# A change to a kernel

A Trainium2 kernel in raw Bass. Each change is traced through the code before it is run; then its result is given, and at the end why.

## The inputs

From the reference program:

~~~python
D_MODEL = 1024
BATCH = 1
SEQ = 256
DEPTH = 2
GRID_W = 64
CTX_LEN = 256
N_MIXERS = 3
CHUNK = 64
EPS = 1e-6
ALPHA = (2 * DEPTH) ** 0.25
BETA = (8 * DEPTH) ** -0.25
M_INNER = 2 * D_MODEL
M_HEADS = 4
M_DV = M_INNER // M_HEADS
M_DQK = M_DV // 2
M_CONV = 3
A_HEADS = 8
A_QLORA = 384
A_KVLORA = 256
A_DNOPE = 128
A_DROPE = 64
A_DV = 128
ROPE_BASE = 10000.0
Q_BLOCK = 128
G_HEADS = 4
G_DK = D_MODEL // (2 * G_HEADS)
G_DV = D_MODEL // G_HEADS
G_RANK = 16
G_TAU = 16.0
FFN_DIM = 2816
FFN_CONV = 3
D_MIX = D_MODEL
N_MIXERS_2 = 4
GROUP_W = D_MIX // N_MIXERS_2
N_PARTS = 10
D_IN = N_PARTS * GROUP_W
CONV_A_K = 31
DIFF_HEADS = 4
DIFF_DQK = GROUP_W // (2 * DIFF_HEADS)
DIFF_DV = 2 * DIFF_DQK
ROPE_HALF = DIFF_DQK // 2
CHUNK_2 = 128
SG_GROUPS = 4
SG_DIM = GROUP_W // SG_GROUPS
CONV_D_K = 3
D_FF = 4 * D_MODEL
_drawn_inputs = setup_inputs
def setup_inputs(seed=0):
    out = dict(first_inputs(seed))
    for name, value in second_inputs(seed + 1).items():
        if name != "x":
            out[name + "_2"] = value
    return out
def setup_inputs(seed=0):
    import zlib
    import numpy as np
    out = dict(_drawn_inputs(seed))
    spreads = {}
    factors = {'ada_b': 3.916,
     'ffn_conv_b': 8.0,
     'm_conv_b': 6.625,
     'm_norm_g': 8.0,
     'a_w_dq': 8.0,
     'a_q_norm': 8.0,
     'a_w_uq': 8.0,
     'a_w_dkv': 4.399,
     'a_kv_norm': 8.0,
     'a_w_ukv': 3.143,
     'a_w_out': 4.073,
     'conv_a_b_2': 8.0,
     'ln_a_g_2': 7.239,
     'ln_a_b_2': 64.0,
     'lam_q1_2': 3.938,
     'lam_k1_2': 5.672,
     'lam_q2_2': 8.0,
     'lam_k2_2': 8.0,
     'subln_g_2': 7.194,
     'sg_ln_g_2': 7.737,
     'sg_ln_b_2': 64.0,
     'sg_b_2': 7.562,
     'norm2_g_2': 3.477}
    for name, (base, spread) in spreads.items():
        noise = np.random.default_rng([zlib.crc32(name.encode()), seed]).standard_normal(out[name].shape)
        drawn = base * np.exp(spread * noise) if base else spread * noise
        out[name] = jnp.asarray(drawn.astype(out[name].dtype))
    for name, factor in factors.items():
        out[name] = (out[name] * factor).astype(out[name].dtype)
    return out
~~~

## The kernel

This version passes the check below. Parts that the changes do not touch are left out, as marked.

~~~python
import math
from contextlib import ExitStack
import numpy as np
import concourse.bass as bass
from concourse import mybir
F32 = mybir.dt.float32
F32R = mybir.dt.float32r
ALU = mybir.AluOpType
ACT = mybir.ActivationFunctionType
AX_X = mybir.AxisListType.X
P = 128
D = 1024
DT = D // P
CTX = 256
T = 512
LAT = slice(CTX, T)
EPS = 1e-6
ALPHA = 4 ** 0.25
NH = 4
FFN_T = 22
# ... lines 21 to 23 left out
UNIT = 1024
# ... lines 25 to 30 left out
DIFF_SCALE = 32 ** -0.5
ADA_PACE = {"og": (1, 1), "up": (0, 1), "v": (1, 1), "qk": (1, 1), "mo": (1, 1), "f1": (0, 1), "z0": (0, 1), "z1": (0, 1),
# ... lines 33 to 51 left out
def plan():
# ... lines 53 to 106 left out
    for u, (ph, g, c, _, _) in enumerate(units):
        count, every = ADA_PACE.get(ph.name, ADA_PACE.get(ph.name[:2], (1, 2)))
        if u < RING or (u - ph.u0) % every or (todo and todo[0] >= 2 * ADA_LAYER and u < mout + 6):
            continue
        for _ in range(min(count, len(todo))):
# ... lines 112 to 121 left out
def dotted_before(name):
    return sum(u < LIN[name].u0 for u, _ in ADA_MACS)
BLOCK_MACS = sum(f < 2 * ADA_LAYER for _, f in ADA_MACS)
# ... lines 125 to 130 stand in the diff
        out[name] = at
        at += n
    return out, at
# ... lines 134 to 142 left out
def score_span(b):
    return (0, slice(b * CTX, (b + 1) * CTX)) if b < 2 else (b - 1, slice(0, T))
# ... lines 145 to 147 left out
def two_stacks(nc, A):
    with ExitStack() as ctx:
        def sb(name, shape, dt=F32, stack=ctx):
            return stack.enter_context(nc.sbuf_tensor(name, shape, dt))
        sems = {}
        def sem(name):
            if name not in sems:
                sems[name] = ctx.enter_context(nc.semaphore(name))
            return sems[name]
# ... lines 157 to 159 left out
        ada_ring = sb("ada_ring", [P, ADA_RING, D])
        ada_junk = sb("ada_junk", [P, D])
        crow = sb("crow", [P, 2, D])
        mod_dot = sb("mod_dot", [P, 2, 48, 2])
        ones = sb("ones", [P, P])
        ident = sb("ident", [P, P])
        vec1 = sb("vec1", [P, NV1])
# ... lines 167 to 172 stand in the diff
        xv = sb("xv", [P, 16 * T])
        X = xv[:, 0:8 * T].rearrange("p (t n) -> p t n", n=T)
        TMP = xv[:, 8 * T:16 * T].rearrange("p (t n) -> p t n", n=T)
        V = xv[:, :].rearrange("p (s e) -> p s e", e=4 * T)
        MEAN, RSTD = TMP[:, 6], TMP[:, 7]
# ... lines 178 to 215 left out
        with ExitStack() as st:
# ... lines 217 to 222 left out
            with ExitStack() as inner:
# ... lines 224 to 233 left out
                vm = sb("vm", [P, 4, D], F32, inner)
# ... lines 235 to 248 left out
        PS = ctx.enter_context(nc.psum_tensor("PS", [P, 8, T], F32))
# ... lines 250 to 257 left out
        def _(sp):
# ... lines 259 to 262 left out
            for i in (4, 0, 5, 1, 6, 2, 7, 3):
                dst = (xv[:] if i < 4 else qk[:].rearrange("p t n -> p (t n)"))[:, (i % 4) * 2 * UNIT:(i % 4 + 1) * 2 * UNIT]
                sp.dma_start(dst, A["ada0"][i]).then_inc(sem(f"ada0_in{i}"), 16)
# ... lines 266 to 282 left out
        def _(pool):
# ... lines 284 to 320 left out
            pool.dma_start(crow[:].rearrange("p v k -> p (v k)"), A["crow"][1:2, :].broadcast_to([P, 2 * D])).then_inc(sem("crow_in1"), 16)
# ... lines 322 to 330 left out
            for l in range(2):
                pool.wait_ge(sem("tile_done"), LIN[f"kv{l}"].t0)
                for name, dst, src in (("drope", drope, A["drope"]), ("drot", drot, A["drot"]), ("sgw", sgw, A["sgw"][l])):
                    pool.dma_start(dst[:], src).then_inc(sem("mix_in"), 16)
# ... lines 335 to 338 left out
            pool.dma_start(A["out"], X[:, :, LAT]).then_inc(sem("out_done"), 16)
        @block.tensor
        def _(pe):
# ... lines 342 to 397 left out
            def sum_squares(n, bank, cols, lhs, width):
                for i in range(n):
                    if i == 0:
                        if ncall[0] > 0:
                            pe.wait_ge(sem("var"), ncall[0])
# ... lines 403 to 405 left out
                    pe.matmul(PS[:, bank, cols], lhs, SQ(nsq[0] - 1)[:, 0:width], start=(i == 0), stop=(i == n - 1))\
                        .then_inc(sem("sq_used"), 1)
            def residual_product(name, hi, lo, full, mean, **more):
                r = rng(full)
                linear(name, hi, lo, **more)
                if mean:
                    nacc[0] += 7
                    pe.wait_ge(sem("tiles_added"), nacc[0])
                    pe.matmul(PS[:, 4, r], ones[:], MEAN[:, r], start=True, stop=True).then_inc(sem("xsum"), 1)
                    sum_squares(8, 5, r, ones[:], T if full else CTX)
                else:
                    pe.wait_ge(sem("var"), ncall[0])
                    ncall[0] += 1
                    nsq[0] += 8
                    pe.wait_ge(sem("sq_used"), nsq[0])
                    pe.matmul(PS[:, 5, r], ones[:], RSTD[:, r], start=True, stop=True).then_inc(sem("xsum"), 1)
# ... lines 422 to 478 left out
            def head_scores(h):
# ... lines 480 to 482 left out
                for b in range(4):
                    if h:
                        pe.wait_ge(sem("pv_used"), 4 * h - 4 + (1, 1, 2, 3)[b])
                    bank, cols = score_span(b)
# ... lines 487 to 490 left out
            def turn_weights(h):
                for b in range(4):
# ... lines 493 to 497 left out
                    for s in range(2 if b < 2 else 4):
                        bank, at = ((4, 5, 3, 3)[s], b * P if s < 2 else (s - 2) * CTX + (b - 2) * P)
# ... lines 500 to 595 left out
            for l in range(2):
# ... lines 597 to 603 left out
                def sum_two(first, what):
# ... lines 605 to 607 left out
                    mm.then_inc(sem("xsum"), 1)
# ... lines 609 to 650 left out
                pe.wait_ge(sem("var"), ncall[0])
# ... lines 652 to 662 left out
                def values(h):
# ... lines 664 to 666 left out
                    for c, nks in ([(slice(0, CTX), 2)] if full else []) + [(LAT, 4)]:
# ... lines 668 to 691 left out
        def _(act):
            nsplit, nsq, nsd, chain = [0], [0], [0], [0]
# ... lines 694 to 709 left out
                split_to(LIN[name].u0 + len(LIN[name].groups) * LIN[name].nch + LEAD)
            def square(ap, width):
                if nsq[0] >= 2:
# ... lines 713 to 723 stand in the diff
            for q in range(4):
                ins = act.activation(crow[:, q // 2, (q % 2) * T:(q % 2 + 1) * T], PS[:, q, :], ACT.Silu)
            ins.then_inc(sem("crow"), 1)
# ... lines 727 to 764 left out
            def q_or_k(i, t):
# ... lines 766 to 768 left out
                act.activation(qk[:, i, :], PS[:, t % BANKS, :], ACT.Copy, scale=1.0 if i < 8 else 1.0 / 16)\
                    .then_inc(sem("free_act"), 1)
                if i == 5:
                    act.wait_ge(sem("gate_neg"), 1)
                    act.activation(gates[:, 4:6, :], gates[:, 4:6, :], ACT.Exp).then_inc(sem("gate_exp"), 1)
                    act.wait_ge(sem("gate_exp"), 1)
                    act.activation(gates[:, 4:6, :], gates[:, 4:6, :], ACT.Ln, bias=1.0).then_inc(sem("gate_ln"), 1)
# ... lines 776 to 779 left out
                if i == 13:
                    act.wait_ge(sem("gcol_t"), 1)
                    act.activation(wgt[:, 3872:3904], PS[:, 4, 32:64], ACT.Exp, scale=-1.0).then_inc(sem("floor"), 1)
# ... lines 783 to 791 left out
            def decays(h):
                for i in range(8):
# ... lines 794 to 801 left out
                    act.activation(WD[:, d, lo + first:hi], PS[:, 4 + d, first:hi - lo], ACT.Exp, bias=mneg[:, d, b, h:h + 1])\
                        .then_inc(sem("expw"), 1)
            def head_squares(h):
# ... lines 805 to 810 left out
                act.activation(hrs, hrs, ACT.Sqrt).then_inc(sem("hsd"), 1)
            def head_norm(h):
                act.wait_ge(sem("hrs"), h + 1)
                for b in range(4):
                    act.activation(gated(h, b), gated(h, b), ACT.Identity, scale=hrs[:, b:b + 1]).then_inc(sem("hs_norm"), 1)
            def head_hi(h, banks):
                for e in range(4):
# ... lines 818 to 820 left out
                    act.activation(hs_hi(i), PS[:, banks[e], :], ACT.Identity, scale=vec1[:, g:g + 1]).then_inc(sem("hs_hi"), 1)
            og = LIN["og"]
            for h in range(NH):
# ... lines 824 to 831 left out
                for b in range(4):
                    lo, hi = w_span(b)
                    act.activation(WD[:, 0, lo:hi], WD[:, 0, lo:hi], ACT.Identity, scale=inv[:, 0, b:b + 1]).then_inc(sem("wscale"), 1)
# ... lines 835 to 848 left out
            only_split("mout")
            def ln_squares(full, n):
                r = rng(full)
# ... lines 852 to 858 stand in the diff
                for t in range(8):
                    act.wait_ge(sem("xn"), 8 * n + t + 1)
                    act.activation(X[:, t, r], X[:, t, r], ACT.Identity, bias=vec1[:, V1["ln_b"] + col + t:V1["ln_b"] + col + t + 1])\
                        .then_inc(sem("xb"), 1)
                    if n_h is not None and t:
                        hi_tile(n_h, t - 1, full)
                if n_h is not None:
                    hi_tile(n_h, 7, full)
            def hi_tile(n, t, full):
                r = rng(full)
                act.wait_ge(sem("h_made"), 8 * n + t + 1)
                act.activation(h_hi[:, t, r], TMP[:, t % 4, r], ACT.Copy).then_inc(sem("h_hi"), 1)
            def conv_ffn(tag, full):
                r = rng(full)
                for half in range(2):
                    ph = LIN[f"{tag}in{half}"]
                    split_to(ph.u0 + ph.nch + LEAD)
                    for f in range(11):
                        act.wait_ge(sem("free_dve"), ph.free0 + 2 * f + 1)
                        act.activation(TMP[:, 2 + f % 2, r], TMP[:, f % 2, r], ACT.Silu).then_inc(sem("sg"), 1)
                        split_to(ph.u0 + (f + 2) * ph.nch + LEAD)
                        act.wait_ge(sem("free_dve"), ph.free0 + 2 * f + 2)
                        act.activation(hid_hi[:, f, r], TMP[:, 4 + f % 2, r], ACT.Copy).then_inc(sem("hid_hi"), 1)
                    only_split(f"{tag}out{half}")
            def mlp(tag, full):
                r = rng(full)
                for half in range(2):
                    ph = LIN[f"{tag}in{half}"]
                    base = hid0[tag] + 16 * half
                    def hi(i):
                        act.wait_ge(sem("prod"), base - 44 + i + 1)
                        act.activation(hid_hi[:, i, r], TMP[:, 4 + i % 2, r], ACT.Copy).then_inc(sem("hid_hi"), 1)
                    def relu(i, t):
# ... lines 892 to 894 left out
                        act.activation(TMP[:, i % 2, r], PS[:, t % BANKS, r], ACT.Relu).then_inc(sem("free_act"), 1)
# ... lines 896 to 914 left out
                square(ckv[:, t, :], T)
            def c_hi(i):
                act.wait_ge(sem("c_made"), i + 1)
# ... lines 918 to 924 stand in the diff
            for t in range(3):
# ... lines 926 to 932 stand in the diff
            phase("uqn", copy_to(lambda i: qn[:, i, :], False))
            phase("uqr", copy_to(lambda i: qr[:, i, :], False))
            def att_copy(i):
# ... lines 936 to 938 left out
                dst = TMP[:, 2:4, :].rearrange("p a (b q) -> p (a b) q", q=CTX)[:, :, (i % 2) * P:(i % 2 + 1) * P]
                act.activation(dst, PS[:, 4 + i % 2, :].rearrange("p (s q) -> p s q", s=4), ACT.Copy)\
                    .then_inc(sem("att_pt"), 1)
            def o_hi(h):
                act.wait_ge(sem("att_o"), h + 1)
                act.activation(h_hi[:, h, LAT], PS[:, 2 + h % 2, 0:CTX], ACT.Copy).then_inc(sem("o_hi"), 1)
            only_split("uqr")
            for i in range(16):
                act.wait_ge(sem("att_nb"), i + 1)
                c = 8 * (i % 2)
                act.activation(TMP[:, i % 2, :], PS[:, i % 2, :], ACT.Exp, bias=small[:, 8 + c:9 + c], scale=MLA_SCALE,
                               accum_out=small[:, 9 + c:10 + c]).then_inc(sem("att_e"), 1)
# ... lines 951 to 960 left out
            def squares_behind(name, full):
                ph, r = LIN[name], rng(full)
                for g in range(5):
                    split_to(ph.u0 + min(g + 1, 4) * ph.nch + LEAD)
                    for t in (2 * g - 2, 2 * g - 1) if g else ():
                        act.wait_ge(sem("free_dve"), ph.free0 + t + 1)
# ... lines 967 to 973 stand in the diff
                        ins = act.activation(h_hi[:, t, c], TMP[:, t % 4, c], ACT.Identity,
                                             bias=mod[:, par, 8 * chunk + t, v:v + 1])
                    ins.then_inc(sem("h_hi"), 1)
            ny, item = [0], [16]
            for l in range(2):
# ... lines 979 to 989 left out
                def z_tile(i, t):
# ... lines 991 to 1002 left out
                            square(z[:, 12 + j, r], n)
                    if i == 10:
# ... lines 1005 to 1011 stand in the diff
                            b = V2["sg_ln_b_2"] + 2 * l + j
                            act.activation(z[:, 12 + j, r], z[:, 12 + j, r], ACT.Identity, bias=vec2[:, b:b + 1])\
# ... lines 1014 to 1030 left out
                def y_hi(j):
                    ny[0] += 1
                    act.wait_ge(sem("y_made"), ny[0] - 2 * l - (0 if j in (4, 5) else 2))
                    act.activation(h_hi[:, j, r], TMP[:, (ny[0] - 1) % 4, r], ACT.Copy).then_inc(sem("y_hi"), 1)
                for j in range(2):
                    act.wait_ge(sem("n2_xc"), 4 * l + 2 + j + 1)
# ... lines 1037 to 1043 stand in the diff
                    if ny[0] > 3:
                        act.wait_ge(sem("y_lo"), ny[0] - 3)
                    act.activation(TMP[:, ny[0] % 4, r], conv[:, j, r], ACT.Silu, bias=vec2[:, b:b + 1],
                                   scale=vec2[:, g:g + 1]).then_inc(sem("conv_y"), 1)
                    act.wait_ge(sem("conv_y"), 2 * l + j + 1)
                    ny[0] += 1
                    act.activation(h_hi[:, j, r], TMP[:, (ny[0] - 1) % 4, r], ACT.Copy).then_inc(sem("y_hi"), 1)
# ... lines 1051 to 1062 left out
                for i, (h, s) in enumerate(items):
# ... lines 1064 to 1066 left out
                    for j in range(2):
                        ins = act.activation(probs[:, i % 2, j, 0:nk], PS[:, 2 * (i % 2) + j, 0:nk], ACT.Exp,
                                             bias=small[:, c + j:c + j + 1], scale=DIFF_SCALE,
                                             accum_out=small[:, c + 2 + j:c + 3 + j])
# ... lines 1071 to 1075 left out
                            y_hi(6 + k - 3)
                probs_copy(len(items) - 1)
                item[0] += len(items)
# ... lines 1079 to 1095 stand in the diff
                    s, w = w_slot(u), A["units_width"][u]
                    dve.wait_ge(sem("w_hi"), u + 1)
                    dve.tensor_tensor(w_lo[:, s, 0:w], raw[:, s, 0:w], w_hi[:, s, 0:w].bitcast(F32), ALU.subtract)\
# ... lines 1099 to 1115 left out
            def chained():
                chain[0] += 1
                return chain[0]
            def phase(name, evacuate):
                ph = LIN[name]
                for g in range(len(ph.groups)):
                    split_to(ph.u0 + (g + 1) * ph.nch + LEAD)
                    for m in range(ph.tpg):
# ... lines 1124 to 1140 stand in the diff
                dve.tensor_scalar(MEAN[:, cols], PS[:, 4, cols], 1.0 / count, None, ALU.mult).then_inc(sem("dve_chain"), 1)
                dve.wait_ge(sem("dve_chain"), chained())
            def modulation(layer, lo, hi, nv=2, gains=()):
# ... lines 1144 to 1153 left out
                bias = vec[:, at + lo:at + hi].rearrange("p (m v) -> p m v", v=1).broadcast_to([P, hi - lo, nv])
                dve.tensor_tensor(mod[:, par, lo:hi, 0:nv], sums, bias, ALU.add).then_inc(sem("mod_read"), 1)
                nmod[0] += 1
                dve.wait_ge(sem("mod_read"), nmod[0])
                for chunk in (1, 4):
                    if lo <= 8 * chunk < hi:
                        scale = mod[:, par, 8 * chunk:8 * chunk + 8, 0:nv]
                        dve.tensor_scalar(scale, scale, 1.0, None, ALU.add).then_inc(sem("dve_chain"), 1)
                        dve.wait_ge(sem("dve_chain"), chained())
                        if gains:
                            g = gains[chunk // 3]
                            gain = vec2[:, g:g + 8].rearrange("p (m v) -> p m v", v=1).broadcast_to([P, 8, nv])
                            dve.tensor_tensor(scale, scale, gain, ALU.mult).then_inc(sem("dve_chain"), 1)
                            dve.wait_ge(sem("dve_chain"), chained())
# ... lines 1168 to 1188 left out
            for t in range(8):
                if t % 4 == 0:
                    dve.wait_ge(sem(f"x0_in{t // 4}"), 16)
                for c, v in halves(True):
                    ins = dve.tensor_scalar(MT[:, t, c], MT[:, t, c], scalar(0, 1, t, v), scalar(0, 0, t, v), ALU.mult, ALU.add)
# ... lines 1194 to 1202 left out
            def conv3(dst, src, taps, bias=None, last=None):
                d, s = segments(dst), segments(src)
                if bias is not None:
                    dve.tensor_scalar(dst, src, taps[1], bias, ALU.mult, ALU.add).then_inc(sem("dve_chain"), 1)
                    dve.wait_ge(sem("dve_chain"), chained())
                else:
                    dve.tensor_scalar(dst, src, taps[1], None, ALU.mult).then_inc(sem("dve_chain"), 1)
                    dve.wait_ge(sem("dve_chain"), chained())
                dve.scalar_tensor_tensor(out=d[:, :, 1:], in0=s[:, :, 0:CTX - 1], scalar=taps[0], in1=d[:, :, 1:],
                                         op0=ALU.mult, op1=ALU.add).then_inc(sem("dve_chain"), 1)
                dve.wait_ge(sem("dve_chain"), chained())
# ... lines 1214 to 1217 left out
                else:
                    ins.then_inc(sem("dve_chain"), 1)
                    dve.wait_ge(sem("dve_chain"), chained())
# ... lines 1221 to 1247 left out
            def forget_gates():
# ... lines 1249 to 1253 left out
                dve.tensor_scalar(gates[:, 4:6, :], gates[:, 2:4, :], -1.0, None, ALU.mult).then_inc(sem("dve_chain"), 1)
                dve.wait_ge(sem("dve_chain"), chained())
                dve.tensor_tensor(gates[:, 4:6, :], gates[:, 4:6, :], gates[:, 2:4, :], ALU.min).then_inc(sem("gate_neg"), 1)
            def gate_sums():
                dve.wait_ge(sem("gate_ln"), 1)
                dve.tensor_scalar(gates[:, 2:4, :], gates[:, 2:4, :], 0.0, None, ALU.min).then_inc(sem("dve_chain"), 1)
                dve.wait_ge(sem("dve_chain"), chained())
                dve.tensor_tensor(gates[:, 2:4, :], gates[:, 2:4, :], gates[:, 4:6, :], ALU.subtract)\
                    .then_inc(sem("dve_chain"), 1)
                dve.wait_ge(sem("dve_chain"), chained())
                def scan(dst, src, op, backward):
                    d, s = gates[:, dst, :], gates[:, src, :]
                    if not backward:
                        dve.tensor_tensor_scan(d, s, s, 0.0, op, ALU.bypass).then_inc(sem("dve_chain"), 1)
                        dve.wait_ge(sem("dve_chain"), chained())
                        return
                    dve.tensor_tensor_scan(d[:, 0:CTX][:, ::-1], s[:, 0:CTX][:, ::-1], s[:, 0:CTX][:, ::-1], 0.0, op, ALU.bypass)\
                        .then_inc(sem("dve_chain"), 1)
                    dve.wait_ge(sem("dve_chain"), chained())
                    dve.tensor_tensor_scan(d[:, LAT][:, ::-1], s[:, LAT][:, ::-1], s[:, LAT][:, ::-1], d[:, 0:1], op, ALU.bypass)\
                        .then_inc(sem("dve_chain"), 1)
                    dve.wait_ge(sem("dve_chain"), chained())
# ... lines 1276 to 1281 left out
                dve.tensor_tensor(gates[:, 4:6, :], gates[:, 4:6, :], gates[:, 2:4, :], ALU.add).then_inc(sem("gate_m"), 1)
# ... lines 1283 to 1300 left out
            def head_weights(h):
                for i in range(8):
# ... lines 1303 to 1305 left out
                    bank, cols = score_span(b)
# ... lines 1307 to 1314 left out
                    .then_inc(sem("dve_chain"), 1)
                dve.wait_ge(sem("dve_chain"), chained())
                dve.tensor_tensor(den, den, floor[:, :, :, h], ALU.max).then_inc(sem("dve_chain"), 1)
                dve.wait_ge(sem("dve_chain"), chained())
                dve.reciprocal(inv, den).then_inc(sem("inv"), 1)
                dve.wait_ge(sem("inv"), h + 1)
                for b in range(4):
# ... lines 1322 to 1324 left out
                    dve.scalar_tensor_tensor(out=WD[:, 0, lo + first:hi], in0=WD[:, 1, lo + first:hi], scalar=inv[:, 1, b:b + 1],
                                             in1=WD[:, 0, lo + first:hi], op0=ALU.mult, op1=ALU.add).then_inc(sem("wsum"), 1)
            def head_gated(h):
# ... lines 1328 to 1332 left out
                dve.tensor_scalar(hrs, hsq, 1.0 / T, EPS, ALU.mult, ALU.add).then_inc(sem("hvar"), 1)
                dve.wait_ge(sem("hsd"), h + 1)
                dve.reciprocal(hrs, hrs).then_inc(sem("hrs"), 1)
# ... lines 1336 to 1347 left out
            dve.tensor_scalar(X[:, :, :], X[:, :, :], ALPHA, None, ALU.mult).then_inc(sem("dve_chain"), 1)
            dve.wait_ge(sem("dve_chain"), chained())
            nacc = [0]
            def residual(name, full, par, chunk, adds=None):
                r = rng(full)
                sq0 = nsq_after[nvar[0]] - 8
                def add_tile(i):
# ... lines 1355 to 1357 left out
                    first = X[:, 0, r] if i == 1 else MEAN[:, r]
                    dve.tensor_tensor(MEAN[:, r], first, X[:, i, r], ALU.add).then_inc(sem("tiles_added"), 1)
                    nacc[0] += 1
                def add_square(i):
                    dve.wait_ge(sem("sq_made"), sq0 + i + 1)
                    if i > 1:
                        dve.wait_ge(sem("sq_used"), sq0 + i)
                    n = r.stop - r.start
                    first = SQ(sq0)[:, 0:n] if i == 1 else RSTD[:, r]
                    dve.tensor_tensor(RSTD[:, r], first, SQ(sq0 + i)[:, 0:n], ALU.add)\
                        .then_inc(sem("sq_used"), 2 if i == 1 else 1)
                def evacuate(i, t):
# ... lines 1370 to 1372 left out
                    for c, v in halves(full):
                        ins = dve.scalar_tensor_tensor(out=X[:, i, c], in0=PS[:, t % BANKS, c], scalar=scalar(par, chunk, i, v),
                                                       in1=X[:, i, c], op0=ALU.mult, op1=ALU.add)
# ... lines 1376 to 1385 left out
            def h_lo_tile(n, t, full):
                r = rng(full)
                dve.wait_ge(sem("h_hi"), 8 * n + t + 1)
                dve.tensor_tensor(h_lo[:, t, r], TMP[:, t % 4, r], h_hi[:, t, r].bitcast(F32), ALU.subtract)\
                    .then_inc(sem("h_lo"), 1)
            def layer_norm(n, full, gcol_at, n_h):
                r = rng(full)
# ... lines 1393 to 1399 stand in the diff
                    if n_h is not None and t > 1:
                        h_lo_tile(n_h, t - 2, full)
                if n_h is not None:
                    h_lo_tile(n_h, 6, full)
                    h_lo_tile(n_h, 7, full)
            def conv_ffn(tag, layer, full):
                r = rng(full)
                dve.wait_ge(sem("h_made"), 16 if full else 32)
                dve.tensor_scalar(X[:, :, r], X[:, :, r], ALPHA, None, ALU.mult).then_inc(sem("dve_chain"), 1)
                dve.wait_ge(sem("dve_chain"), chained())
                for half in range(2):
                    ph = LIN[f"{tag}in{half}"]
                    base = hid0[tag] + 11 * half
                    def lo(f):
                        dve.wait_ge(sem("hid_hi"), base + f + 1)
                        dve.tensor_tensor(hid_lo[:, f, r], TMP[:, 4 + f % 2, r], hid_hi[:, f, r].bitcast(F32), ALU.subtract)\
                            .then_inc(sem("hid_lo"), 1)
                    split_to(ph.u0 + ph.nch + LEAD)
                    for f in range(11):
# ... lines 1419 to 1421 left out
                        bias = col(vec1, V1["ffn_conv_b"] + layer * FFN_T + tile)
# ... lines 1423 to 1425 left out
                        conv3(TMP[:, f % 2, r], PS[:, t % BANKS, r], taps, bias, last="free_dve")
# ... lines 1427 to 1433 left out
                        dve.tensor_tensor(TMP[:, 4 + f % 2, r], TMP[:, 2 + f % 2, r], PS[:, (t + 1) % BANKS, r], ALU.mult)\
# ... lines 1435 to 1440 left out
            modulation(1, 16, 48, 1)
            layer_norm(1, True, 8, 2)
            dve.tensor_scalar(X[:, :, LAT], X[:, :, LAT], ALPHA, None, ALU.mult).then_inc(sem("dve_chain"), 1)
# ... lines 1444 to 1450 stand in the diff
                j = i if i < 2 else i - 2
                dve.tensor_tensor(dst[:, j, :], src[:, j, :], hi[:, j, :].bitcast(F32), ALU.subtract).then_inc(sem("c_lo"), 1)
            for t in range(2):
                dve.scalar_tensor_tensor(out=ckv[:, t, :], in0=ckv[:, t, :], scalar=col(vec1, V1["a_kv_norm"] + t),
                                         in1=RSTD, op0=ALU.mult, op1=ALU.mult).then_inc(sem("c_made"), 1)
            c_lo(0)
# ... lines 1457 to 1463 stand in the diff
            for i in (2, 3, 4):
                c_lo(i)
            for name in ("ukv", "uqn", "uqr"):
                only_split(name)
            def rotate(i, n, n0, ap, table, bank):
                dve.wait_ge(sem("rot"), n0 + min(i // 2 * 2 + 2, n))
                tmp = TMP[:, i, 0:CTX]
                dve.tensor_tensor(tmp, PS[:, bank + i // 2, (i % 2) * CTX:(i % 2 + 1) * CTX], table[:, 1, :], ALU.mult)
                dve.tensor_tensor(ap, ap, table[:, 0, :], ALU.mult).then_inc(sem("dve_chain"), 1)
                dve.wait_ge(sem("dve_chain"), chained())
                dve.tensor_tensor(ap, ap, tmp, ALU.add).then_inc(sem("roped"), 1)
            for i in range(5):
                rotate(i, 5, 0, kr[:, LAT] if i == 4 else qr[:, i, :], arope, 4)
            dve.wait_ge(sem("roped"), 5)
            def mla_probs(i):
                c = 8 * (i % 2)
                dve.wait_ge(sem("att_e"), i + 1)
                dve.reciprocal(small[:, 11 + c:12 + c], small[:, 9 + c:10 + c]).then_inc(sem("dve_chain"), 1)
                dve.wait_ge(sem("dve_chain"), chained())
                dve.tensor_scalar(scale_of(i, 0), ident[:], small[:, 11 + c:12 + c], None, ALU.mult)\
                    .then_inc(sem("att_p"), 1)
            def o_lo(h):
                dve.wait_ge(sem("o_hi"), h + 1)
                dve.tensor_tensor(h_lo[:, h, LAT], PS[:, 2 + h % 2, 0:CTX], h_hi[:, h, LAT].bitcast(F32), ALU.subtract)\
                    .then_inc(sem("o_lo"), 1)
            for i in range(16):
                c = 8 * (i % 2)
                dve.wait_ge(sem("att_s"), i + 1)
                dve.tensor_reduce(small[:, 10 + c:11 + c], PS[:, i % 2, :], AX_X, ALU.max).then_inc(sem("dve_chain"), 1)
                dve.wait_ge(sem("dve_chain"), chained())
                dve.tensor_scalar(small[:, 8 + c:9 + c], small[:, 10 + c:11 + c], -MLA_SCALE, None, ALU.mult)\
# ... lines 1495 to 1502 left out
            dve.wait_ge(sem("vec2_in"), 16)
            modulation(2, 0, 48, gains=(V2["norm1_g_2"], V2["norm2_g_2"]))
# ... lines 1505 to 1511 stand in the diff
                        ins = dve.scalar_tensor_tensor(out=h_lo[:, t, c], in0=TMP[:, t % 4, c], scalar=scalar(par, chunk, t, v),
                                                       in1=h_hi[:, t, c].bitcast(F32), op0=ALU.add, op1=ALU.subtract)
                    ins.then_inc(sem("h_lo"), 1)
                for t in range(8):
                    if t >= 4:
                        dve.wait_ge(sem("h_lo"), 8 * n_h + t - 3)
                    for c, v in halves(full):
                        ins = dve.scalar_tensor_tensor(out=TMP[:, t % 4, c], in0=X[:, t, c], scalar=scalar(par, chunk + 1, t, v),
                                                       in1=RSTD[:, c], op0=ALU.mult, op1=ALU.mult)
# ... lines 1521 to 1524 left out
            def mlp(tag, full, par):
                r = rng(full)
                for half in range(2):
                    name = f"{tag}in{half}"
                    base = hid0[tag] + 16 * half
                    def lo(i):
                        dve.wait_ge(sem("hid_hi"), base + i + 1)
                        dve.tensor_tensor(hid_lo[:, i, r], TMP[:, 4 + i % 2, r], hid_hi[:, i, r].bitcast(F32), ALU.subtract)\
                            .then_inc(sem("hid_lo"), 1)
                    def square_relu(i, t):
                        dve.wait_ge(sem("free_act"), LIN[name].free0 + i + 1)
                        dve.wait_ge(sem("hid_lo"), base + i - 1)
                        dve.tensor_tensor(TMP[:, 4 + i % 2, r], TMP[:, i % 2, r], TMP[:, i % 2, r], ALU.mult)\
# ... lines 1538 to 1544 left out
            for l in range(2):
# ... lines 1546 to 1556 left out
                seqs = slice(0, 2) if full else slice(1, 2)
                def gated_linear_unit():
                    dve.memset(glu[:].rearrange("p j s n -> p (j s n)"), 0.0).then_inc(sem("dve_chain"), 1)
                    dve.wait_ge(sem("dve_chain"), chained())
# ... lines 1561 to 1564 left out
                    ins.then_inc(sem("dve_chain"), 1)
                    dve.wait_ge(sem("dve_chain"), chained())
                def tap(k, j):
                    dst, src = segments(conv[:, j, r]), glu[:, j, seqs, k:k + CTX]
                    w = col(vec2, V2["conv_a_w_2"] + (31 * l + k) * 2 + j)
                    if k == 0:
                        ins = dve.tensor_scalar(dst, src, w, col(vec2, V2["conv_a_b_2"] + 2 * l + j), ALU.mult, ALU.add)
                    else:
                        dve.wait_ge(sem("tap"), 60 * l + 2 * k + j - 1)
                        ins = dve.scalar_tensor_tensor(out=dst, in0=src, scalar=w, in1=dst, op0=ALU.mult, op1=ALU.add)
# ... lines 1575 to 1577 left out
                for g in range(len(zp.groups)):
                    split_to(zp.u0 + (g + 1) * zp.nch + LEAD)
                    if g == 2:
                        gated_linear_unit()
                        a = 56 + 4 * l
                        dve.tensor_tensor(small[0:32, 48:50], small[0:32, a:a + 2], small[0:32, a + 2:a + 4], ALU.mult)\
                            .then_inc(sem("lam_prod"), 1)
                    if g == 4:
                        mean(CTX, r)
                        for j in range(2):
                            dve.tensor_tensor(z[:, 12 + j, r], z[:, 12 + j, r], MEAN[:, r], ALU.subtract)\
                                .then_inc(sem("n2_xc"), 1)
                    if g == 5:
                        dve.wait_ge(sem("lam_exp"), l + 1)
                        dve.tensor_tensor(small[:, 52:53], small[:, 51:52], small[:, 50:51], ALU.subtract)\
                            .then_inc(sem("dve_chain"), 1)
                        dve.wait_ge(sem("dve_chain"), chained())
                        dve.tensor_scalar(small[:, 53:54], small[:, 52:53], -lam_init, None, ALU.add).then_inc(sem("lam"), 1)
                        dve.tensor_scalar(small[:, 54:55], col(vec2, V2["subln_g_2"] + l), 1.0 - lam_init, None, ALU.mult)\
# ... lines 1597 to 1603 stand in the diff
                                                     op0=ALU.mult, op1=ALU.mult).then_inc(sem("sv_n"), 1)
                    if g >= 2:
                        for k, j in taps[:CONV_TAPS]:
# ... lines 1607 to 1611 left out
                for i in range(4):
                    rotate(i, 4, 5 + 4 * l, z[:, 4 + i, LAT], drope, 0)
                mean(CTX, r)
                for j in range(2):
                    dve.tensor_tensor(conv[:, j, r], conv[:, j, r], MEAN[:, r], ALU.subtract).then_inc(sem("n2_xc"), 1)
                def y_slot():
                    if ny[0] - 3 > 0:
                        dve.wait_ge(sem("y_lo"), ny[0] - 3)
                    ny[0] += 1
                    return TMP[:, (ny[0] - 1) % 4, r]
                def y_lo(j, at):
                    dve.wait_ge(sem("y_hi"), at)
                    dve.tensor_tensor(h_lo[:, j, r], TMP[:, (at - 1) % 4, r], h_hi[:, j, r].bitcast(F32), ALU.subtract)\
                        .then_inc(sem("y_lo"), 1)
                dve.wait_ge(sem("roped"), 5 + 4 * (l + 1))
                for j in range(2):
                    dve.wait_ge(sem("sg_mm"), 2 * l + j + 1)
                    dve.wait_ge(sem("gelu_u"), 2 * l + j + 1)
                    out = y_slot()
                    bias = sgb[:, j, :].rearrange("p (c q) -> p c q", c=1).broadcast_to([P, n // P, P])
                    dve.tensor_tensor(out.rearrange("p (c q) -> p c q", q=P), PS[:, 5 + j, r].rearrange("p (c q) -> p c q", q=P),
# ... lines 1633 to 1639 stand in the diff
                    y_lo(4 + j, 8 * l + 1 + j)
                    ny[0] += 1
                def short_conv(j):
                    out = y_slot()
                    dve.tensor_tensor(z[:, 16 + j, r], z[:, 16 + j, r], z[:, 18 + j, r], ALU.mult)\
                        .then_inc(sem("dve_chain"), 1)
                    dve.wait_ge(sem("dve_chain"), chained())
                    conv3(out, z[:, 16 + j, r], [col(vec2, V2["conv_d_w_2"] + (3 * l + k) * 2 + j) for k in range(3)])
                    dve.tensor_tensor(out, out, z[:, 14 + j, r], ALU.mult).then_inc(sem("y_made"), 1)
# ... lines 1649 to 1657 left out
                def probabilities(i):
# ... lines 1659 to 1661 left out
                    dve.reciprocal(small[:, c + 6:c + 8], small[:, c + 2:c + 4]).then_inc(sem("dve_chain"), 1)
                    dve.wait_ge(sem("dve_chain"), chained())
                    dve.tensor_tensor(small[:, c + 7:c + 8], small[:, c + 7:c + 8], small[:, 53:54], ALU.mult)\
                        .then_inc(sem("dve_chain"), 1)
                    dve.wait_ge(sem("dve_chain"), chained())
                    dve.tensor_scalar(scale_of(i, 0), ident[:], small[:, c + 6:c + 7], None, ALU.mult)
                    dve.tensor_scalar(scale_of(i, 1), ident[:], small[:, c + 7:c + 8], None, ALU.mult)\
                        .then_inc(sem("att_p"), 1)
                def out_tile(j):
                    dve.wait_ge(sem("att_o"), 8 + 4 * l + 2 * j + 2)
                    dve.tensor_copy(TMP[:, j, r], PS[:, 6, r]).then_inc(sem("ot"), 1)
                for i, (h, s) in enumerate(items):
                    nk, c = (CTX if s < 2 else T), 8 + 8 * (i % 2)
                    dve.wait_ge(sem("att_s"), base + i + 1)
                    for j in range(2):
                        ins = dve.tensor_reduce(small[:, c + 4 + j:c + 5 + j], PS[:, 2 * (i % 2) + j, 0:nk], AX_X, ALU.max)
                    ins.then_inc(sem("dve_chain"), 1)
                    dve.wait_ge(sem("dve_chain"), chained())
                    dve.tensor_scalar(small[:, c:c + 2], small[:, c + 4:c + 6], -DIFF_SCALE, None, ALU.mult).then_inc(sem("att_nb"), 1)
# ... lines 1681 to 1683 left out
                    if h == 2 and i == 2 * len(toks) + 1:
                        dve.wait_ge(sem("y_lo"), 8 * l + 6)
                        out_tile(0)
# ... lines 1687 to 1695 stand in the diff
                    y_lo(2 + j, 8 * l + 7 + j)
# ... lines 1697 to 1703 stand in the diff
def tiles_of(a):
    return np.ascontiguousarray(a.T.reshape(-1, P, a.shape[0]).transpose(1, 0, 2))
def columns_of(arrays, spec):
# ... lines 1707 to 1724 left out
def kernel(**inputs):
# ... lines 1726 to 1737 left out
    ada = np.concatenate([a[n][l].T.reshape(ADA_LAYER, P, D) for n in ("ada_w", "ada_w_2") for l in range(2)])
    shift, scale = a["ada_w"][0][:, :D], a["ada_w"][0][:, D:2 * D]
    ada0 = np.concatenate([part.reshape(4, 2, P, UNIT).transpose(0, 2, 1, 3).reshape(4, P, 2 * UNIT)
                           for part in (shift, scale.T)])
# ... lines 1742 to 1746 left out
    arrays = {
        "weights": weights,
        "ada": np.ascontiguousarray(ada[ADA0:]),
        "crow": np.ascontiguousarray(np.stack([np.concatenate([a["c" + s].reshape(D), a["c_ctx" + s].reshape(D)])
# ... lines 1751 to 1782 left out
~~~

## The check

Each version is built for the chip and then run in the instruction-level simulator with its race detector on. The run must end, and the outputs must be finite and agree with the reference within bounds. A version can fail by a data race, a semaphore race, a deadlock, NaN or inf, wrong values, a read of memory that it has not written, or a refusal by the build. The simulator fills memory that was never written with NaN and refuses most reads of bytes that still belong to an earlier tile.

## Change 1, to the kernel above

~~~diff
--- before.py
+++ after.py
@@ -125,6 +125,7 @@
 assert dotted_before("mout") + ADA0 >= ADA_LAYER and dotted_before("dkv") + ADA0 >= 2 * ADA_LAYER
 assert dotted_before("kv0") + ADA0 >= 3 * ADA_LAYER and dotted_before("kv1") == len(ADA_MACS)
 nsq_after = list(np.cumsum([8, 8, 2, 3, 8, 8] + [8, 2, 2, 1, 1, 8] * 2 + [8]).tolist())
+RMS_SUMS = {5: 7, 6: 8, 7: 11, 8: 12}
 def columns(spec):
     at, out = 0, {}
     for name, n in spec:
@@ -167,6 +168,7 @@
         cond = sb("cond", [P, 2, 8, 2])
         mod = sb("mod", [P, 2, 48, 2])
         small = sb("small", [P, 64])
+        eps = sb("eps", [P, 1])
         with ExitStack() as st:
             h0_hi = sb("h0_hi", [P, 8, T], F32R, st)
             h0_lo = sb("h0_lo", [P, 8, T], F32R, st)
@@ -713,11 +715,17 @@
                     act.wait_ge(sem("sq_used"), nsq[0] - 1)
                 act.activation(SQ(nsq[0])[:, 0:width], ap, ACT.Square).then_inc(sem("sq_made"), 1)
                 nsq[0] += 1
-            def root(ap):
+            def root(ap, bank, cols, count, xsum=None):
+                if xsum:
+                    act.wait_ge(sem("xsum"), xsum)
+                else:
+                    act.wait_ge(sem("sq_used"), nsq_after[nsd[0]])
                 nsd[0] += 1
+                act.activation(ap, PS[:, bank, cols], ACT.Ln, scale=1.0 / count, bias=eps[:]).then_inc(sem("var"), 1)
                 act.wait_ge(sem("var"), nsd[0])
-                act.activation(ap, ap, ACT.Sqrt).then_inc(sem("sd"), 1)
+                act.activation(ap, ap, ACT.Exp, scale=-0.5).then_inc(sem("rstd"), 1)
             act.wait_ge(sem("consts_in"), 96)
+            act.wait_ge(sem("eps"), 1)
             act.activation(cond[:].rearrange("p a b c -> p (a b c)"), cond[:].rearrange("p a b c -> p (a b c)"),
                            ACT.Silu).then_inc(sem("cond"), 1)
             act.wait_ge(sem("crow_mm"), 1)
@@ -852,7 +860,7 @@
                 for t in range(8):
                     act.wait_ge(sem("xc"), 8 * n + t + 1)
                     square(X[:, t, r], T if full else CTX)
-                root(RSTD[:, r])
+                root(RSTD[:, r], 5, r, D)
             def layer_norm(n, full, col, n_h):
                 ln_squares(full, n)
                 r = rng(full)
@@ -918,7 +926,7 @@
                 dst, src = (ckv_hi[:, i, :], ckv[:, i, :]) if i < 2 else (cq_hi[:, i - 2, :], cq[:, i - 2, :])
                 act.activation(dst, src, ACT.Copy).then_inc(sem("c_hi"), 1)
             phase("dkr", copy_to(lambda i: kr[:, :]))
-            root(RSTD)
+            root(RSTD, 5, slice(0, T), CTX)
             c_hi(0)
             c_hi(1)
             phase("dq", copy_to(lambda i: cq[:, i, :], False))
@@ -926,7 +934,7 @@
                 act.wait_ge(sem("free_act"), LIN["dq"].free0 + t + 1)
                 square(cq[:, t, :], CTX)
             phase("ukn", copy_to(lambda i: kn[:, i, :]))
-            root(MEAN[:, 0:CTX])
+            root(MEAN[:, 0:CTX], 5, slice(0, CTX), 3 * P)
             for i in (2, 3, 4):
                 c_hi(i)
             phase("ukv", copy_to(lambda i: vm[:, i % 4, (i // 4) * T:(i // 4 + 1) * T]))
@@ -967,7 +975,7 @@
                         square(X[:, t, r], T if full else CTX)
             def rms(n_h, full, chunk, par):
                 r = rng(full)
-                root(RSTD[:, r])
+                root(RSTD[:, r], 5, r, D, RMS_SUMS.get(n_h))
                 for t in range(8):
                     act.wait_ge(sem("h_made"), 8 * n_h + t + 1)
                     for i, (c, v) in enumerate(halves(full)):
@@ -1005,7 +1013,7 @@
                         act.wait_ge(sem("lam_mm"), l + 1)
                         act.activation(small[:, 50:52], PS[:, 6, 0:2], ACT.Exp).then_inc(sem("lam_exp"), 1)
                     if i == 12:
-                        root(RSTD[:, r])
+                        root(RSTD[:, r], 5, r, CTX)
                     if i == 13:
                         for j in range(2):
                             act.wait_ge(sem("sv_n"), 2 * l + j + 1)
@@ -1037,7 +1045,7 @@
                     square(conv[:, j, r], n)
                 for j in (4, 5):
                     y_hi(j)
-                root(RSTD[:, r])
+                root(RSTD[:, r], 5, r, CTX)
                 for j in range(2):
                     act.wait_ge(sem("conv_n"), 2 * l + j + 1)
                     g, b = V2["ln_a_g_2"] + 2 * l + j, V2["ln_a_b_2"] + 2 * l + j
@@ -1079,17 +1087,18 @@
                 for j in range(2):
                     act.wait_ge(sem("ot"), 2 * l + j + 1)
                     square(TMP[:, j, r], n)
-                    root(RSTD[:, r])
+                    root((RSTD, MEAN)[j][:, r], 5, r, 64)
                 for j in (2, 3):
                     y_hi(j)
                 squares_behind(f"wo{l}", full)
                 rms(5 + 2 * l, full, 3, l)
                 mlp(f"g{l}", full)
-            root(RSTD[:, LAT])
+            root(RSTD[:, LAT], 5, LAT, D, RMS_SUMS[8])
         @block.vector
         def _(dve):
             nstep = [0]
             nsplit, nvar, chain, nmean, ny, natt, nmod = [0], [0], [0], [0], [0], [0], [0]
+            dve.memset(eps[:], EPS).then_inc(sem("eps"), 1)
             def split_to(n):
                 while nsplit[0] < min(n, len(UNITS)):
                     u = nsplit[0]
@@ -1124,17 +1133,10 @@
                         evacuate(g * ph.tpg + m, ph.t0 + g * ph.tpg + m)
             def only_split(name):
                 split_to(LIN[name].u0 + len(LIN[name].groups) * LIN[name].nch + LEAD)
-            def rstd(bank, count, cols, dst, added=False):
+            def rstd(added=False):
                 nvar[0] += 1
-                if added:
-                    nmean[0] += 1
-                    dve.wait_ge(sem("xsum"), nmean[0])
-                else:
-                    dve.wait_ge(sem("sq_used"), nsq_after[nvar[0] - 1])
-                dve.tensor_scalar(dst, PS[:, bank, cols], 1.0 / count, EPS, ALU.mult, ALU.add).then_inc(sem("var"), 1)
-                dve.wait_ge(sem("sd"), nvar[0])
-                dve.reciprocal(dst, dst).then_inc(sem("dve_chain"), 1)
-                dve.wait_ge(sem("dve_chain"), chained())
+                nmean[0] += added
+                dve.wait_ge(sem("rstd"), nvar[0])
             def mean(count, cols):
                 nmean[0] += 1
                 dve.wait_ge(sem("xsum"), nmean[0])
@@ -1393,7 +1395,7 @@
                 mean(D, r)
                 for t in range(8):
                     dve.tensor_tensor(X[:, t, r], X[:, t, r], MEAN[:, r], ALU.subtract).then_inc(sem("xc"), 1)
-                rstd(5, D, r, RSTD[:, r])
+                rstd()
                 for t in range(8):
                     dve.scalar_tensor_tensor(out=X[:, t, r], in0=X[:, t, r], scalar=col(vec1, V1["ln_g"] + gcol_at + t),
                                              in1=RSTD[:, r], op0=ALU.mult, op1=ALU.mult).then_inc(sem("xn"), 1)
@@ -1444,7 +1446,7 @@
             dve.wait_ge(sem("dve_chain"), chained())
             only_split("dkv")
             only_split("dkr")
-            rstd(5, CTX, slice(0, T), RSTD)
+            rstd()
             def c_lo(i):
                 dve.wait_ge(sem("c_hi"), i + 1)
                 dst, src, hi = (ckv_lo, ckv, ckv_hi) if i < 2 else (cq_lo, cq, cq_hi)
@@ -1457,7 +1459,7 @@
             c_lo(1)
             only_split("dq")
             only_split("ukn")
-            rstd(5, 3 * P, slice(0, CTX), MEAN[:, 0:CTX])
+            rstd()
             for t in range(3):
                 dve.scalar_tensor_tensor(out=cq[:, t, :], in0=cq[:, t, :], scalar=col(vec1, V1["a_q_norm"] + t),
                                          in1=MEAN[:, 0:CTX], op0=ALU.mult, op1=ALU.mult).then_inc(sem("c_made"), 1)
@@ -1505,7 +1507,7 @@
             layer_norm(3, False, 24, None)
             def rms(n_h, full, par, chunk):
                 r = rng(full)
-                rstd(5, D, r, RSTD[:, r], added=n_h > 4)
+                rstd(n_h > 4)
                 def lo(t):
                     dve.wait_ge(sem("h_hi"), 8 * n_h + t + 1)
                     for c, v in halves(full):
@@ -1597,7 +1599,7 @@
                             .then_inc(sem("dve_chain"), 1)
                         dve.wait_ge(sem("dve_chain"), chained())
                     if g == 6:
-                        rstd(5, CTX, r, RSTD[:, r])
+                        rstd()
                         for j in range(2):
                             gain = col(vec2, V2["sg_ln_g_2"] + 2 * l + j)
                             dve.scalar_tensor_tensor(out=z[:, 12 + j, r], in0=z[:, 12 + j, r], scalar=gain, in1=RSTD[:, r],
@@ -1633,7 +1635,7 @@
                                       bias, ALU.add).then_inc(sem("sg_used"), 1)
                     dve.wait_ge(sem("sg_used"), 2 * l + j + 1)
                     dve.tensor_tensor(out, out, z[:, 10 + j, r], ALU.mult).then_inc(sem("y_made"), 1)
-                rstd(5, CTX, r, RSTD[:, r])
+                rstd()
                 for j in range(2):
                     dve.tensor_tensor(conv[:, j, r], conv[:, j, r], RSTD[:, r], ALU.mult).then_inc(sem("conv_n"), 1)
                 for j in range(2):
@@ -1687,9 +1689,9 @@
                 out_tile(1)
                 natt[0] += len(items)
                 for j in range(2):
-                    rstd(5, 64, r, RSTD[:, r])
+                    rstd()
                     out = y_slot()
-                    dve.scalar_tensor_tensor(out=out, in0=TMP[:, j, r], scalar=small[:, 54:55], in1=RSTD[:, r],
+                    dve.scalar_tensor_tensor(out=out, in0=TMP[:, j, r], scalar=small[:, 54:55], in1=(RSTD, MEAN)[j][:, r],
                                              op0=ALU.mult, op1=ALU.mult).then_inc(sem("y_made"), 1)
                     dve.wait_ge(sem("y_made"), 6 * l + 5 + j)
                 for j in range(2):
@@ -1697,7 +1699,7 @@
                 residual(f"wo{l}", full, l, 2, "squares")
                 rms(5 + 2 * l, full, l, 3)
                 mlp(f"g{l}", full, l)
-            rstd(5, D, LAT, RSTD[:, LAT], added=True)
+            rstd(True)
             for t in range(8):
                 dve.scalar_tensor_tensor(out=X[:, t, LAT], in0=X[:, t, LAT], scalar=col(vec2, V2["final_g_2"] + t),
                                          in1=RSTD[:, LAT], op0=ALU.mult, op1=ALU.mult).then_inc(sem("final"), 1)
~~~

### Trace

1. Hunks in order.
 - `RMS_SUMS = {5: 7, 6: 8, 7: 11, 8: 12}` is added.
 - An SBUF tensor `eps` [P, 1] is added.
 - ACT `root` gains bank, cols, count and xsum. It waits on `xsum` or `sq_used`, runs Ln from PSUM bank 5 (increments `var`), then Exp with scale -0.5 (increments `rstd`). ACT waits on `eps` once.
 - Root calls get their operands: layer norm (D), dkv (CTX), dq (384, into MEAN), `rms` (D, with RMS_SUMS), z at i == 12 (CTX), conv (CTX), attention (64, RSTD then MEAN), final (D, sum 12).
 - DVE memsets `eps`. `rstd` keeps only its counters and a wait on `rstd`.
 - DVE calls are shortened. The second attention output reads MEAN.

2. `eps`. `dve.memset(eps[:], EPS).then_inc(sem("eps"), 1)` is the first DVE instruction, and `act.wait_ge(sem("eps"), 1)` comes before every `root`. The [P, 1] fp32 bias is the kind of pointer operand ScalarE takes, and `1.0 / count` is an immediate scale. The tensor holds 4 bytes per partition. The full SBUF total cannot be formed. The written values are defined before the first Ln.

3. Arithmetic. The old result was 1/sqrt(s/count + EPS). The new one is exp(-0.5·ln(s/count + EPS)), which is the same function. The argument is positive because the sums are of squares. Counts match the old ones: 1024, 256, 384, 1024, 256, 256, 64, 1024. ScalarE may read PSUM and computes in fp32. The Trainium skill gives exp an error of up to 165 ULP, about 1e-5 relative, on a scale factor; the old path used the table Sqrt.

4. Do the `sq_used` thresholds agree? Old DVE code incremented `nvar` and then used `nsq_after[nvar[0] - 1]`. New ACT code uses `nsq_after[nsd[0]]` before its increment, so the index is the same. Call order on ACT is ln0, ln1, dkv, dq, ln2, ln3, then per layer rms, z, conv, att0, att1, rms, then final. That matches `[8, 8, 2, 3, 8, 8] + [8, 2, 2, 1, 1, 8] * 2 + [8]`. First thresholds are 8, 16, 18, 21; the last entry is replaced by xsum. DVE calls `rstd` in the same order, so `rstd` values 1 to 19 pair one to one.

5. Do the xsum numbers agree? Four layer norms call `mean`: 1 to 4. Layer 0 has `mean` at g == 4 (5) and for conv (6), wo0 gives 7 for `rms(5)`, and g0 gives 8 for the next `rms(6)`. Layer 1 has means 9 and 10, wo1 gives 11 for `rms(7)`, and g1 gives 12 for the end. The table holds exactly these; n_h = 4 yields None, matching `n_h > 4` being false. `nmean[0] += added` adds True as 1, so the later `mean` waits of 9 and 10 survive.

6. Removed waits on DVE: `xsum`, `sq_used`, `sd`, and the chain after reciprocal. DVE now waits for `rstd`, which ACT posts on Exp, after its own wait on `var`, after the sum. Any later DVE event therefore still implies the sum was read. The in-place Exp is separated from Ln by `act.wait_ge(sem("var"), nsd[0])`, so the same-engine read-after-write is guarded. The printed code no longer increments `sd`; left-out lines cannot be searched for another waiter.

7. PE side: does releasing bank 5 on `var` still hold? `pe.wait_ge(sem("var"), ncall[0])` precedes the next square sum, and `var` is now attached to the ACT instruction that reads the bank. It fires on completion of that read. PE reading RSTD for the squares path follows `pe.wait_ge(sem("sq_used"), nsq[0])`, fed by DVE adds that come after DVE's last `rstd` wait. Ln having finished without Exp is therefore never enough to admit PE to RSTD.

8. New hazard: ACT now overwrites RSTD without DVE program order. Is each old DVE reader done?
 - Layer norms: ACT waits `xc` up to 8n + 8 before `root`, and those DVE subtractions come after all earlier RSTD readers on the strictly FIFO engine. MEAN is not written here.
 - dkv: the last readers post `xn`; ACT waited `xn` for all eight tiles of norm 1.
 - dq writes MEAN[:, 0:CTX]: its last readers post `xc` of norm 1, also waited for.
 - rms(4): readers post `xn` up to 32, waited for in ACT's layer norm.
 - z at i == 12: readers are the TMP products of rms, covered by `act.wait_ge(sem("h_made"), 8 * n_h + t + 1)` through t = 7.
 - conv: readers post `sv_n`, and ACT at i == 13 waits 2l + 1 and 2l + 2.
 - att0: readers post `conv_n`, waited for both j.

9. att1 is the awkward case. ACT may finish square(TMP[:, 1]) and its root while DVE still reads RSTD for output j = 0; nothing makes ACT wait for that `y_made`. With one buffer this would be a race. `root((RSTD, MEAN)[j][:, r], 5, r, 64)` sends j = 1 to MEAN, and DVE reads `in1=(RSTD, MEAN)[j][:, r]`. MEAN's previous readers are the conv subtractions posting `n2_xc`; ACT waited through 4l + 4. The y slots use TMP 0 to 3, so slot 6 is untouched.

10. Squares path. DVE `add_square` writes RSTD after both attention `rstd` waits, so ACT's writes are finished. ACT's next root then waits `xsum` 7. PE posts it on the ones-by-RSTD matmul, which itself waited for all eight `sq_used` units. Both DVE's writes and PE's read precede Ln. The same holds for 8, 11 and 12; middle trip n_h = 6 reads 8.

11. Bank 5 against the gating product. DVE reads `PS[:, 5 + j, r]` for j = 0 before its old `rstd`. Could ACT's Ln meet that read? The conv square sum overwrites the same bank and columns, and ACT waits for `sq_used` of that sum. The exact PE wait before that overwrite is in a left-out line; Ln reads strictly after the overwrite, so it adds no conflict that the overwrite does not already face. For j = 1, DVE reads bank 6, a different bank.

12. Cycles. Root's new wait on `sq_used` needs only ACT squares already issued plus PE. The xsum wait needs DVE adds, which precede DVE's `rstd` wait, and ACT squares issued earlier by `squares_behind`. The old path waited through the same chain via `var`. For att1, DVE waits for rstd of att0 before producing anything ACT needs, while ACT needs only `ot` 2, posted by `out_tile(1)` before the loop. No cycle forms.

13. Weighing. Counters, thresholds and operands agree, and every printed overwrite has a closing wait. The riskiest new access is ACT's early write for the second attention norm, closed by its move to MEAN together with the `n2_xc` waits. Remaining doubt lies in left-out lines and the SBUF total. The forecast is that the version passes.

Verdict before the run: it passes the check (chance of passing: 84 in 100).

### Result

The version passed the check. It also gave the right result on a Trainium2 chip.

## Why change 1 passed

A near version failed with a data race:

~~~text
RaceCondition: Single-core race (core 0)
WRITE(xv) without proper synchronization with prior op READ(xv) which is DVE instruction #1567, but this WRITE is only synchronized with DVE instructions through #1566.
Prior Instruction I-21292 : DVE TensorScalarPtr wait:S[y_lo]>=3 out=[dt.float32@xv_set+5120:[[8192, 128], [1, 512]]] in=[dt.float32@xv_set+4096:[[8192, 128], [1, 512]], dt.float32@small_set+54:[[64, 128], [1, 1]], dt.float32@xv_set+7680:[[8192, 128], [1, 512]]] op0=AluOpType.mult reverse0=False op1=AluOpType.mult reverse1=False apply_transpose=False is_tensor_scalar_addr=False is_scalar_tensor_tensor=True is_tensor_tensor_scan=False negate_second_output=False  update:S[y_made]++1
[cut]
~~~

From that version to this one:

~~~diff
--- before.py
+++ after.py
@@ -1088,5 +1088,5 @@
                     act.wait_ge(sem("ot"), 2 * l + j + 1)
                     square(TMP[:, j, r], n)
-                    root(RSTD[:, r], 5, r, 64)
+                    root((RSTD, MEAN)[j][:, r], 5, r, 64)
                 for j in (2, 3):
                     y_hi(j)
@@ -1692,5 +1692,5 @@
                     rstd()
                     out = y_slot()
-                    dve.scalar_tensor_tensor(out=out, in0=TMP[:, j, r], scalar=small[:, 54:55], in1=RSTD[:, r],
+                    dve.scalar_tensor_tensor(out=out, in0=TMP[:, j, r], scalar=small[:, 54:55], in1=(RSTD, MEAN)[j][:, r],
                                              op0=ALU.mult, op1=ALU.mult).then_inc(sem("y_made"), 1)
                     dve.wait_ge(sem("y_made"), 6 * l + 5 + j)
~~~

The change moves the first write of the normaliser from DVE to ACT. Before it, DVE wrote `RSTD` itself with `dve.tensor_scalar(dst, ...)` and ACT's Sqrt waited for `var`; in the attention pair DVE's own `dve.wait_ge(sem("y_made"), 6 * l + 5 + j)` protected its j = 0 read from its j = 1 write. After it, ACT's write needs a wait of its own, and the attention pair is where a shared `RSTD` would have none. For j = 1 ACT waits for `ot` and for PE's square sum, never for the `y_made` of j = 0. The line that holds is `root((RSTD, MEAN)[j][:, r], 5, r, 64)`, with DVE's `in1=(RSTD, MEAN)[j][:, r]`.

The near version used `RSTD` for both. Its message names the prior read: out at 5120 is TMP slot 2, in0 at 4096 is slot 0, in1 at 7680 is slot 7, which is `RSTD`, scaled by `small` column 54 and posting `y_made`. That is the j = 0 output in layer 0 (512 columns). The write is cut from the message; it is likely ACT's Ln of the j = 1 `root`, ordered with DVE only through #1566. `MEAN` is free by then: its last readers post `n2_xc`, and ACT waits up to 4l + 4.

The deciding rule, an overwrite by another engine must wait for the last reader, comes from the message and the code.

The trace in hindsight. The forecast was right. Step 9 decided it: it found that "nothing makes ACT wait for that `y_made`", predicted the race with one buffer, and closed it with `MEAN`; the near version's message shows that read of `RSTD`. Recounted: 6 + 12 + 1 = 19 roots, xsum 7, 8, 11 and 12, `n2_xc` up to 4l + 4. The trace's xsum numbers rest partly on the unprinted call of the first `rms` in each layer, step 8 on the unprinted increment of `h_made`, and step 11 on an unprinted PE wait before the bank 5 overwrite. The pass settles these, and the open doubts over the SBUF total and a leftover `sd` waiter, for the simulator; the chip run gave the right result as well.

To carry over. When a result's first write moves from the engine that also reads it to another engine, check for each reuse of the buffer that the new writer waits for the last read. Back-to-back uses in a short loop need either such a wait or a second buffer whose own last readers are already waited for.
